# A change to a kernel

A Trainium2 kernel in Tile. Each change is traced through the code before it is run; then its result is given, and at the end why.

## The inputs

From the reference program:

~~~python
D_MODEL = 1024
BATCH = 1
SEQ = 512
DEPTH = 1
N_HEADS = 8
HEAD_DIM = 64
ATTN_WIDTH = N_HEADS * HEAD_DIM
MOBA_BLOCK = 256
MOBA_TOPK = 3
Q_BLOCK = 128
POOL_WINDOWS = (2, 4, 8, 16)
N_POOL_GROUPS = 4
POOL_WIDTH = D_MODEL // 2
POOL_GROUP = POOL_WIDTH // N_POOL_GROUPS
N_BUCKETS = 32
MAX_DISTANCE = 128
D_FF = 2816
CONV_WIDTH = 3
N_BRANCHES = 2
ALPHA = (2.0 * DEPTH) ** 0.25
BETA = (8.0 * DEPTH) ** -0.25
LN_EPS = 1e-5
IN_COLS = 3 * ATTN_WIDTH + POOL_WIDTH + N_BRANCHES * D_MODEL
NEG = -1e30
kernel_name = "hybrid_moba_pool_gated_deepnorm"
_drawn_inputs = setup_inputs
def setup_inputs(seed: int = 0) -> dict:
    key = jax.random.key(seed)
    ks = jax.random.split(key, 20)
    f32 = jnp.float32
    nrm = lambda k, shape, s: jax.random.normal(k, shape, f32) * s
    x = jax.random.normal(ks[0], (BATCH, SEQ, D_MODEL), f32)
    w_in = nrm(ks[1], (DEPTH, D_MODEL, IN_COLS), D_MODEL ** -0.5)
    col_scale = jnp.ones((IN_COLS,), f32).at[2 * ATTN_WIDTH:3 * ATTN_WIDTH].set(BETA)
    w_in = w_in * col_scale
    rel_bias = nrm(ks[2], (N_HEADS, N_BUCKETS), 0.5)
    w_pool_group = nrm(ks[3], (DEPTH, N_POOL_GROUPS, POOL_GROUP, POOL_GROUP), POOL_GROUP ** -0.5)
    pool_scale = 1.0 + nrm(ks[4], (DEPTH, POOL_WIDTH), 0.02)
    w_branch_attn = nrm(ks[5], (DEPTH, ATTN_WIDTH, D_MODEL), ATTN_WIDTH ** -0.5 * BETA)
    w_branch_pool = nrm(ks[6], (DEPTH, POOL_WIDTH, D_MODEL), POOL_WIDTH ** -0.5 * BETA)
    w_out = nrm(ks[7], (DEPTH, D_MODEL, D_MODEL), D_MODEL ** -0.5 * BETA)
    ln1_g = 1.0 + nrm(ks[8], (DEPTH, D_MODEL), 0.02)
    ln1_b = nrm(ks[9], (DEPTH, D_MODEL), 0.02)
    w_ffn_in = nrm(ks[10], (DEPTH, D_MODEL, 2 * D_FF), D_MODEL ** -0.5)
    conv_w = nrm(ks[11], (DEPTH, CONV_WIDTH, D_FF), CONV_WIDTH ** -0.5)
    conv_b = nrm(ks[12], (DEPTH, D_FF), 0.01)
    w_ffn_out = nrm(ks[13], (DEPTH, D_FF, D_MODEL), D_FF ** -0.5 * BETA)
    ln2_g = 1.0 + nrm(ks[14], (DEPTH, D_MODEL), 0.02)
    ln2_b = nrm(ks[15], (DEPTH, D_MODEL), 0.02)
    return {"x": x, "w_in": w_in, "rel_bias": rel_bias, "w_pool_group": w_pool_group,
            "pool_scale": pool_scale, "w_branch_attn": w_branch_attn, "w_branch_pool": w_branch_pool,
            "w_out": w_out, "ln1_g": ln1_g, "ln1_b": ln1_b, "w_ffn_in": w_ffn_in,
            "conv_w": conv_w, "conv_b": conv_b, "w_ffn_out": w_ffn_out,
            "ln2_g": ln2_g, "ln2_b": ln2_b}
def setup_inputs(seed=0):
    import zlib
    import numpy as np
    out = dict(_drawn_inputs(seed))
    spreads = {}
    factors = {'rel_bias': 8.0,
     'pool_scale': 25.232,
     'w_branch_attn': 3.195,
     'ln1_g': 2.857,
     'ln1_b': 2.706,
     'conv_b': 22.808,
     'ln2_g': 8.253,
     'ln2_b': 8.231}
    for name, (base, spread) in spreads.items():
        noise = np.random.default_rng([zlib.crc32(name.encode()), seed]).standard_normal(out[name].shape)
        drawn = base * np.exp(spread * noise) if base else spread * noise
        out[name] = __import__('jax').numpy.asarray(drawn.astype(out[name].dtype))
    for name, factor in factors.items():
        out[name] = (out[name] * factor).astype(out[name].dtype)
    return out
~~~

## The kernel

This version passes the check below.

~~~python
import math
from contextlib import ExitStack
import concourse.bass as bass
import concourse.tile as tile
from concourse import mybir
from concourse._compat import with_exitstack
F32 = mybir.dt.float32
F32R = mybir.dt.float32r
AF = mybir.ActivationFunctionType
ALU = mybir.AluOpType
PSUM = bass.MemoryType.PSUM
P = 128
S = 512
D = 1024
KT = D // P
NT = S // P
H = 8
DH = 64
DFF = 2816
NF = DFF // P
POOL_WINDOWS = (2, 4, 8, 16)
N_BUCKETS = 32
MAX_DISTANCE = 128
ALPHA = 2.0 ** 0.25
EPS = 1e-5
NEG = -1e30
STRIP = 640
PAD = 16
LEAD = 3
RING = 5
TMP = 4
PLAIN = (3, 2)
WARM = 7
KH = NF // 2
TAIL = 8
GSEVEN = 4
SEVEN = tuple(range(4, 18))
AHEAD = {"A": 4, "X": 5, "D": 6}
PRODUCTS = ("T3", "B11", "B21", "T1", "T2", "B22", "T4")
@with_exitstack
def layer_kernel(ctx: ExitStack, tc: tile.TileContext, xT, x, w_v, w_c, rel_bias, invcnt, w_group,
                 pscale, w_br, w_out, lnr, w_fi, convp, w_fo, out):
    nc = tc.nc
    const = ctx.enter_context(tc.tile_pool(name="const", bufs=1))
    wp = ctx.enter_context(tc.tile_pool(name="wp", bufs=1))
    edge = ctx.enter_context(tc.tile_pool(name="edge", bufs=1, side="right"))
    edge.tile([P, 8], F32, name="edge_t")
    actp = ExitStack()
    act = actp.enter_context(tc.tile_pool(name="act", bufs=1, side="right"))
    ps = ctx.enter_context(tc.tile_pool(name="ps", bufs=8, space=PSUM))
    dram = ctx.enter_context(tc.tile_pool(name="dram", bufs=1, space=bass.MemoryType.DRAM))
    def bank(name):
        return ps.tile([P, S], F32, tag="ps", name=name)
    def flip(v):
        (pst, pn), (_, n) = v.ap
        return bass.AP(tensor=v.tensor, offset=v.offset + P - 1, ap=[[pst, pn], [P, n // P], [-1, P]])
    def split(hi, lo, src, copy=None):
        if copy:
            copy(hi, src)
        else:
            nc.scalar.activation(hi, src, AF.Copy)
        state["lo"] = nc.vector.tensor_tensor(lo, src, hi.bitcast(F32), op=ALU.subtract)
        return state["lo"]
    pairs = S // P
    first = {"q": 0, "k": 4, "p": 8, "g": 12}
    chunks = [w_v[c] for c in range(4)]
    at = {}
    pair_of = {}
    def add(key, *tiles):
        at[key] = len(chunks)
        chunks.extend(tiles)
    def add_seven(key, *two):
        pair_of[key] = two
        for q in "AXDY":
            add((*key, q), (key, q))
    for j in PLAIN:
        add(("p", j), w_c[first["p"] + j])
    add_seven(("i", 0), w_c[first["p"]], w_c[first["p"] + 1])
    for p in range(pairs):
        add_seven(("i", 1 + p), w_c[first["q"] + p], w_c[first["k"] + p])
    fill = [("g", 8 * g + f) for f in range(GSEVEN) for g in range(2)]
    for n, j in fill:
        add((n, j), w_c[first[n] + j])
    for f in range(KT - 1):
        add(("br", f), w_br[f])
    for f in range(GSEVEN, KT):
        add_seven(("g", f), w_c[first["g"] + f], w_c[first["g"] + KT + f])
    add(("br", KT - 1), w_br[KT - 1])
    WO0 = len(chunks)
    chunks += [w_out[k * P:(k + 1) * P, :] for k in range(KT)]
    FI0 = len(chunks)
    for f in range(NF):
        if f in SEVEN:
            add_seven(("f", f), w_fi[2 * f], w_fi[2 * f + 1])
        else:
            add(("f", f, "a"), w_fi[2 * f])
            add(("f", f, "u"), w_fi[2 * f + 1])
    FO0 = len(chunks)
    chunks += [(p, c) for p in PRODUCTS for c in range((KH + 1) // 2)]
    ready = {}
    state = {"next": 0, "limit": WO0 - 1}
    def fetch(pool=None, early=None):
        i = state["next"]
        state["next"] = i + 1
        for q, ahead in AHEAD.items():
            while coming[q]:
                key = coming[q][0]
                n, f = key
                if not homes.get((n, q)) or at[n, f, q] > i + (ahead if q != "A" or (n, f - 1) in pair_of else 0):
                    break
                fetch_raw(coming[q].pop(0), q)
        if isinstance(chunks[i], tuple):
            ready[i] = (fetch_fo if i >= FO0 else fetch_seven)(i, *chunks[i])
            return
        raw = wp.tile([P, D], F32, tag="wraw", name=f"wraw{i}", bufs=3)
        if pool is None:
            hi = wp.tile([P, D], F32R, tag="whi", name=f"whi{i}", bufs=RING)
            lo = wp.tile([P, D], F32R, tag="wlo", name=f"wlo{i}", bufs=RING)
        else:
            hi = pool.tile([P, D], F32R, name=f"whi{i}")
            lo = pool.tile([P, D], F32R, name=f"wlo{i}")
        parts = 2 if early else 1
        for c in range(parts):
            sl = slice(c * (D // parts), (c + 1) * (D // parts))
            (nc.scalar if early else nc.sync).dma_start(raw[:, sl], chunks[i][:, sl])
            split(hi[:, sl], lo[:, sl], raw[:, sl], fast if early and c == 0 else None)
            if c == 0 and early:
                early()
        ready[i] = (hi, lo)
    raws = {}
    pending = []
    coming = {q: list(pair_of) for q in "DAX"}
    def araw(f):
        return wp.tile([P, D], F32, tag="wraw", name=f"araw{f}", bufs=3)
    homes = {(n, "A"): araw for n in "igf"}
    def fetch_raw(key, q):
        a, u = pair_of[key]
        r = raws[key, q] = homes[key[0], q](key[1])
        if q == "A":
            nc.sync.dma_start(r, a)
        elif q == "D":
            nc.sync.dma_start(r, u[:, S:])
        else:
            v = r.rearrange("p (a c) -> p a c", a=2)
            (pst, pn), (est, _) = u.ap
            nc.sync.dma_start(v, bass.AP(tensor=u.tensor, offset=u.offset, ap=[[pst, pn], [0, 2], [est, S]]))
            state["acc"] = nc.gpsimd.dma_start(
                v, bass.AP(tensor=a.tensor, offset=a.offset, ap=[[pst, pn], [u.offset + S - a.offset, 2], [est, S]]),
                accum_op=ALU.add)
    def fetch_seven(i, key, q):
        n = S if q == "D" else D
        raw = raws[key, "A" if q == "Y" else q]
        if q == "Y":
            for c, o in ((slice(0, S), raws[key, "X"][:, S:]), (slice(S, D), raw[:, :S])):
                nc.vector.tensor_tensor(raw[:, c], o, raw[:, c], op=ALU.add)
        hi = wp.tile([P, D], F32R, tag="whi", name=f"whi{i}", bufs=RING)[:, :n]
        lo = wp.tile([P, D], F32R, tag="wlo", name=f"wlo{i}", bufs=RING)[:, :n]
        split(hi, lo, raw)
        return hi, lo
    def half(name, sl):
        return w_fo[int(name[1]) - 1, 2 - int(name[2])][:, sl]
    def piece(c):
        return slice(c * D, min((c + 1) * D, KH * S))
    def fetch_fo(i, name, c):
        sl = piece(c)
        n = sl.stop - sl.start
        step = {"T3": "=B11", "B11": "+B12", "T1": "+B22", "T2": "+B21", "T4": None}
        if name in step:
            raw = tw[:, sl]
        else:
            raw = wp.tile([P, D], F32, tag="wraw", name=f"wraw{i}", bufs=3)[:, :n]
            nc.sync.dma_start(raw, half(name, sl))
        hi = wp.tile([P, D], F32R, tag="whi", name=f"whi{i}", bufs=RING)[:, :n]
        lo = wp.tile([P, D], F32R, tag="wlo", name=f"wlo{i}", bufs=RING)[:, :n]
        split(hi, lo, raw)
        then = step.get(name)
        if then and then[0] == "+":
            nc.gpsimd.dma_start(raw, half(then[1:], sl), accum_op=ALU.add)
        elif then:
            nc.sync.dma_start(raw, half(then[1:], sl))
        return hi, lo
    def weights(i):
        while state["next"] <= min(i + LEAD, state["limit"]):
            fetch()
        return ready[i]
    def mm3(out_, w, a, start, stop, pin=False, **kw):
        (wh, wl), (ah, al) = w, a
        ins = nc.tensor.matmul(out_, wh, ah, start=start, stop=False, **kw)
        if pin:
            tc.keep_in_program_order(ins)
        nc.tensor.matmul(out_, wh, al, start=False, stop=False, **kw)
        nc.tensor.matmul(out_, wl, ah, start=False, stop=stop, **kw)
    def split3(v, a):
        return tuple(t.rearrange("p (a c) -> p a c", a=a) for t in v)
    t1, t2 = slice(0, 256), slice(256, 512)
    k1, k2 = slice(0, 4), slice(4, 8)
    parts = ("nT1", "T3", "nT2", "T4")
    def flush():
        if pending:
            pending.pop()()
    def t_form(n, tt, b11, b12, b21, b22):
        if n in ("nT1", "T3"):
            v, a = {"nT1": (b11, b11), "T3": (b12, b22)}[n]
            nc.vector.tensor_tensor(v, a, b12, op=ALU.subtract)
        else:
            v, a = {"nT2": (b22, b11), "T4": (b21, b22)}[n]
            nc.vector.scalar_tensor_tensor(v, a, -1.0, v, op0=ALU.mult, op1=ALU.subtract)
        split(*tt[n], v)
    def s_mm(key, q, part, act_, b, start, pin=False):
        wh, wl = split3(weights(at[(*key, q)]), 4 if q == "D" else KT)
        for k in range(4):
            mm3(b, (wh[:, 4 * part + k, :], wl[:, 4 * part + k, :]), (act_[0][:, k, :], act_[1][:, k, :]),
                start and k == 0, k == 3, pin and k == 0, skip_group_check=not start)
    def seven(key, whole, tt, y, u, done, between=None):
        ba, bb, bc = (bank(f"s{q}{key[0]}{key[1]}") for q in "abc")
        chain, low, c11 = ba[:, 256:], bb[:, :256], bc[:, :256]
        def b_(k, t):
            return whole[0][:, k, t], whole[1][:, k, t]
        s_mm(key, "A", 0, b_(k1, t1), chain, True)
        nc.scalar.activation(y, chain, AF.Copy)
        s_mm(key, "A", 1, b_(k2, t1), c11, True)
        flush()
        s_mm(key, "X", 0, tt["T3"], low, True)
        nc.scalar.activation(u[:, t2], low, AF.Copy)
        s_mm(key, "Y", 0, tt["nT2"], chain, False)
        nc.scalar.activation(u[:, t1], chain, AF.Copy)
        s_mm(key, "D", 0, tt["T4"], low, False)
        nc.vector.tensor_tensor(u[:, t1], u[:, t1], low, op=ALU.add)
        if between:
            between()
        s_mm(key, "X", 1, tt["nT1"], chain, False, between)
        nc.vector.tensor_tensor(u[:, t2], u[:, t2], chain, op=ALU.add)
        state["add"] = nc.vector.tensor_tensor(ba[:, t1], y, c11, op=ALU.add)
        def close():
            s_mm(key, "Y", 1, b_(k2, t2), chain, False, between)
            done(ba, u)
        pending.append(close)
    def fast(hi, src):
        for copy, c in ((nc.vector.tensor_copy, slice(0, 192)), (first_copy, slice(192, 512))):
            copy(hi[:, c], src[:, c])
    def first_copy(hi, src):
        nc.scalar.activation(hi, src, AF.Copy)
    xT_hi = act.tile([P, KT, S], F32R, tag="actT_hi", name="xT_hi")
    xT_lo = act.tile([P, KT, S], F32R, tag="actT_lo", name="xT_lo")
    keepp = ExitStack()
    zT = keepp.enter_context(tc.tile_pool(name="keepz", bufs=1)).tile([P, 4, S], F32, name="zT")
    attn = ExitStack()
    av = attn.enter_context(tc.tile_pool(name="av", bufs=3, side="right", reuse_waits="tile"))
    strips = {}
    wg_raw = av.tile([P, 4, P], F32, tag="strip", name="wg_raw")
    pooling = ExitStack()
    pb = pooling.enter_context(tc.tile_pool(name="pb", bufs=1, side="right", reuse_waits="tile"))
    phase = ExitStack()
    pw = phase.enter_context(tc.tile_pool(name="pw", bufs=1, reuse_waits="tile"))
    pw.tile([P, 16], F32, name="pw_gap")
    ti = {n: tuple(pw.tile([P, 4, 256], F32R, name=f"i{n}_{q}") for q in ("hi", "lo")) for n in parts}
    pw.tile([P, 48], F32, name="pw_gap2")
    xr = [pw.tile([P, 4, S], F32, name=f"xr{n}") for n in range(2)]
    eps_t = const.tile([P, 1], F32, name="eps_t")
    nc.gpsimd.memset(eps_t, EPS)
    dummy = const.tile([P, 1], F32, name="dummy")
    nc.scalar.activation(dummy, eps_t, AF.Copy)
    warm = const.tile([P, S], mybir.dt.bfloat16, name="warm")
    nc.vector.memset(warm, 0.0)
    wb_ = bank("warm_ps")
    for i in range(WARM):
        nc.tensor.matmul(wb_, warm[:, :P], warm, start=True, stop=True)
    def load_x(kt, xk, c=slice(0, S), copy=None):
        state["x"] = nc.sync.dma_start(xk[:, c], xT[kt * P:(kt + 1) * P, c])
        state["xlo"] = split(xT_hi[:, kt, c], xT_lo[:, kt, c], xk[:, c], copy)
    for kt in range(KT):
        xk = xr[kt // 4][:, kt % 4, :]
        if kt == 0:
            load_x(kt, xk, slice(0, 256), nc.vector.tensor_copy)
            fetch(early=lambda: load_x(kt, xk, slice(256, 512), nc.vector.tensor_copy))
        else:
            load_x(kt, xk)
            if kt % 2 == 0:
                fetch()
    behind = ExitStack()
    behind.enter_context(tc.issue_after(state["x"].ins))
    rel = const.tile([H, N_BUCKETS], F32, name="rel")
    nc.sync.dma_start(rel, rel_bias)
    cinv = const.tile([P, PAD], F32, name="cinv")
    nc.sync.dma_start(cinv, bass.AP(tensor=invcnt.tensor, offset=invcnt.offset, ap=[[0, P], [1, PAD]]))
    psc = const.tile([P, 4], F32, name="psc")
    nc.sync.dma_start(psc, pscale)
    cvp = const.tile([P, NF, 4], F32, name="cvp")
    nc.sync.dma_start(cvp, convp)
    ident = const.tile([P, P], F32, name="ident")
    nc.gpsimd.memset(ident, 1.0)
    nc.gpsimd.affine_select(ident, ident, pattern=[[-1, P]], base=0, channel_multiplier=1,
                            compare_op=ALU.is_equal, fill=0.0)
    nc.sync.dma_start(wg_raw, w_group)
    wg_hi, wg_lo = (pb.tile([P, 4, P], F32R, name=f"wg_{q}") for q in ("hi", "lo"))
    split(wg_hi, wg_lo, wg_raw)
    behind.close()
    F_d = dram.tile([H, STRIP], F32, name="F_d")
    def load_strip(h):
        strips[h] = av.tile([P, S], F32, tag="strip", name=f"strip{h}")
        nc.gpsimd.dma_start(strips[h], bass.AP(tensor=F_d.tensor, offset=F_d.offset + h * STRIP,
                                               ap=[[1, P], [1, S]]))
    def make_table():
        F_sb = av.tile([P, S], F32, tag="strip", name="F_sb")
        neg = av.tile([P, S], F32, tag="strip", name="neg")
        nc.gpsimd.memset(neg[:H, :STRIP - S], NEG)
        (pst, pn), _ = rel.ap
        runs, lo_ = _bucket_runs(), 0
        while runs:
            b, n = runs.pop(0)
            step = 0
            if n == 1:
                while runs and runs[0] == [b + n, 1]:
                    step, n = -1, n + 1
                    runs.pop(0)
            at_ = rel.offset + b - step * (n - 1)
            nc.vector.tensor_copy(F_sb[:H, S - lo_ - n:S - lo_],
                                  bass.AP(tensor=rel.tensor, offset=at_, ap=[[pst, pn], [step, n]]))
            lo_ += n
        return F_sb, neg
    def write_table(F_sb, neg):
        nc.gpsimd.dma_start(F_d[:, :S], F_sb[:H, :])
        nc.gpsimd.dma_start(F_d[:, S:], neg[:H, :STRIP - S])
    vv = av.tile([P, NT, H * DH], F32, name="vv", bufs=1)
    bs = [bank(f"v{j}") for j in range(NT)]
    for kt in range(KT):
        wh, wl = split3(weights(kt // 2), 2)
        wh, wl = wh[:, kt % 2, :], wl[:, kt % 2, :]
        xs_ = [(xT_hi[:, kt, j * P:(j + 1) * P], xT_lo[:, kt, j * P:(j + 1) * P]) for j in range(NT)]
        last = kt == KT - 1
        if last:
            for j in range(NT):
                mm3(bs[j], xs_[j], (wh, wl), False, True)
                nc.scalar.activation(vv[:, j, :], bs[j], AF.Copy)
        else:
            for n, (a, b) in enumerate(((0, 0), (1, 0), (0, 1))):
                for j in range(NT):
                    nc.tensor.matmul(bs[j], xs_[j][a], (wh, wl)[b], start=kt == 0 and n == 0, stop=False)
    gslot = {}
    dif = {}
    Q1 = {}
    K1 = {}
    KL = {}
    def head(h, *behind):
        p, e = divmod(h, 2)
        own, oth = slice(e * DH, (e + 1) * DH), slice((1 - e) * DH, (2 - e) * DH)
        qb, kb = raw_q[p], raw_k[p]
        Q1[h] = av.tile([P, S], F32R, tag="q1", name=f"q1_{h}")
        K1[h] = av.tile([P, S], F32R, tag="k1", name=f"k1_{h}")
        KL[h] = av.tile([P, S], F32R, tag="kl", name=f"kl_{h}")
        with ExitStack() as held:
            for ins in behind:
                held.enter_context(tc.issue_after(ins.ins))
            nc.scalar.activation(K1[h][own, :], kb[own, :], AF.Copy, scale=-1.0)
            nc.vector.scalar_tensor_tensor(KL[h][own, :], kb[own, :], -1.0, K1[h][own, :].bitcast(F32),
                                           op0=ALU.mult, op1=ALU.subtract)
            nc.scalar.activation(flip(Q1[h][own, :]), qb[own, :], AF.Copy, scale=DH ** -0.5)
            nc.vector.scalar_tensor_tensor(flip(Q1[h][oth, :]), qb[own, :], DH ** -0.5,
                                           flip(Q1[h][own, :]).bitcast(F32), op0=ALU.mult, op1=ALU.subtract)
        for t in (K1[h], KL[h]):
            nc.sync.dma_start(t[oth, :].bitcast(F32), t[own, :].bitcast(F32))
    sums = {}
    def pool_sum(j, b, sign=1.0, eng=None):
        eng = eng or nc.gpsimd
        w = POOL_WINDOWS[j]
        pt = pb.tile([P, PAD + S], F32, tag="tmp", name=f"pt{j}", bufs=TMP)
        nc.gpsimd.memset(pt[:, :PAD], 0.0)
        nc.scalar.activation(pt[:, PAD:], b, AF.Copy, scale=sign)
        cur, sh = pt, 1
        while sh < w:
            nxt = pb.tile([P, PAD + S], F32, tag="tmp", name=f"pw{j}_{sh}", bufs=TMP)
            o = 2 * sh - 1
            eng.tensor_tensor(nxt[:, o:], cur[:, o:], cur[:, o - sh:PAD + S - sh], op=ALU.add)
            cur, sh = nxt, 2 * sh
        sums[j] = pt, cur
    def pool_dif(j, *behind):
        w = POOL_WINDOWS[j]
        pt, cur = sums.pop(j)
        with ExitStack() as held:
            for ins in behind:
                held.enter_context(tc.issue_after(ins.ins))
            d = pb.tile([P, S], F32, tag="tmp", name=f"dif{j}", bufs=TMP)
            nc.vector.scalar_tensor_tensor(d, cur[:, PAD:], 1.0 / w, pt[:, PAD:], op0=ALU.mult, op1=ALU.subtract)
            nc.vector.tensor_tensor(d[:, :w - 1], cur[:, PAD:PAD + w - 1], cinv[:, :w - 1], op=ALU.mult)
            nc.vector.tensor_tensor(d[:, :w - 1], d[:, :w - 1], pt[:, PAD:PAD + w - 1], op=ALU.subtract)
            dd = pb.tile([P, 2, S], F32R, tag="dif", name=f"difs{j}", bufs=2)
            dif[j] = dd[:, 0, :], dd[:, 1, :]
            split(*dif[j], d)
    def pool_out(j):
        b = bank(f"zb{j}")
        mm3(b, (wg_hi[:, j, :], wg_lo[:, j, :]), dif[j], True, True)
        nc.scalar.activation(zT[:, j, :], b, AF.Copy, scale=psc[:, j:j + 1])
    def in_tile(kind, j):
        wh, wl = split3(weights(at[kind, j]), KT)
        b = bank(f"{kind}{j}")
        for kt in range(KT):
            mm3(b, (wh[:, kt, :], wl[:, kt, :]), (xT_hi[:, kt, :], xT_lo[:, kt, :]), kt == 0, kt == KT - 1)
        if kind == "p":
            pool_sum(j, b, eng=nc.vector if j == PLAIN[0] else None)
        else:
            gslot[j] = gates[:, len(gslot), :]
            nc.vector.tensor_copy(gslot[j], b)
    with tc.issue_after(state["xlo"].ins):
        t_form(parts[0], ti, xr[0][:, :, t1], xr[0][:, :, t2], xr[1][:, :, t1], xr[1][:, :, t2])
    for n in parts[1:]:
        t_form(n, ti, xr[0][:, :, t1], xr[0][:, :, t2], xr[1][:, :, t1], xr[1][:, :, t2])
    with tc.issue_after(state["lo"].ins):
        table = make_table()
    homes["i", "X"] = lambda n: xr[0][:, n % 2 * 2:n % 2 * 2 + 2, :].rearrange("p a c -> p (a c)")
    homes["i", "D"] = lambda n: xr[1][:, n % 2, :]
    raw_q = {}
    raw_k = {}
    in_tile("p", PLAIN[0])
    pool_dif(PLAIN[0])
    in_tile("p", PLAIN[1])
    def heads_done(p, ba):
        raw_q[p] = av.tile([P, S], F32, tag="rq", name=f"rq{p}")
        state["copy"] = nc.scalar.activation(raw_q[p], ba, AF.Copy)
    Ps = {}
    nms = {}
    exps = {}
    PTs = {}
    offs = [0, P, 3 * P, 6 * P]
    def scores(h):
        if h + 2 < H:
            load_strip(h + 2)
        pp = aw.tile([P, 10 * P], F32, tag="pp", name=f"pp{h}")
        nm = aw.tile([P, NT], F32, tag="nm", name=f"nm{h}")
        rs = aw.tile([P, NT], F32, tag="rs", name=f"rs{h}")
        b01 = bank(f"sc{h}_01")
        dst = [b01[:, :2 * P], b01[:, 2 * P:], bank(f"sc{h}_2")[:, :3 * P], bank(f"sc{h}_3")]
        for i in range(NT):
            n = max(2, i + 1) * P
            q = slice(i * P, (i + 1) * P)
            nc.tensor.matmul(dst[i], Q1[h][:, q], K1[h][:, :n], start=True, stop=False)
            nc.tensor.matmul(dst[i], Q1[h][:, q], KL[h][:, :n], start=False, stop=True)
        for i in range(NT):
            n = (i + 1) * P
            nc.vector.tensor_tensor_reduce(out=pp[:, offs[i]:offs[i] + n], in0=dst[i][:, :n],
                                           in1=strips[h][:, S - n:], scale=1.0, scalar=-3.0e38,
                                           op0=ALU.add, op1=ALU.max, accum_out=nm[:, i:i + 1])
        nms[h] = nc.vector.tensor_scalar(nm, nm, -1.0, None, op0=ALU.mult)
        for i in range(NT):
            n = (i + 1) * P
            exps[h] = nc.scalar.activation(pp[:, offs[i]:offs[i] + n], pp[:, offs[i]:offs[i] + n], AF.Exp,
                                           bias=nm[:, i:i + 1], accum_out=rs[:, i:i + 1])
        nc.vector.reciprocal(rs, rs)
        for i in range(NT):
            n = (i + 1) * P
            nc.gpsimd.tensor_scalar(pp[:, offs[i]:offs[i] + n], pp[:, offs[i]:offs[i] + n], rs[:, i:i + 1], 1.0,
                                    op0=ALU.mult, op1=ALU.mult)
        Ps[h] = pp
    for n in range(1 + pairs):
        if n == 0:
            u, done = xr[1][:, 3, :], lambda ba, u: pool_sum(0, ba)
        else:
            u = raw_k[n - 1] = av.tile([P, S], F32, tag="rk", name=f"rk{n - 1}")
            done = lambda ba, u, p=n - 1: heads_done(p, ba)
        seven(("i", n), (xT_hi, xT_lo), ti, xr[1][:, 2, n % 2 * 256:n % 2 * 256 + 256], u, done)
        if n == 0:
            pool_dif(PLAIN[1], state["add"])
            with tc.issue_after(state["acc"].ins):
                write_table(*table)
        elif n == 1:
            pool_dif(0, state["add"])
            pool_sum(1, xr[1][:, 3, :], -1.0)
            for j in PLAIN:
                pool_out(j)
        elif n == 2:
            pool_dif(1, state["add"])
            with tc.issue_after(state["acc"].ins):
                load_strip(0)
                load_strip(1)
            head(0, state["add"], state["copy"])
        elif n == 3:
            pool_out(0)
            pool_out(1)
            head(1, state["add"], state["copy"])
            pooling.close()
            aw = attn.enter_context(tc.tile_pool(name="aw", bufs=3, side="right", reuse_waits="tile"))
            scores(0)
    phase.close()
    keep = keepp.enter_context(tc.tile_pool(name="keep", bufs=1, reuse_waits="tile"))
    gates = keep.tile([P, 2 * GSEVEN, S], F32, name="gates")
    oT = keep.tile([P, 4, S], F32, name="oT")
    zT_hi = keep.tile([P, 4, S], F32R, name="zT_hi")
    zT_lo = keep.tile([P, 4, S], F32R, name="zT_lo")
    ap = attn.enter_context(tc.tile_pool(name="ap", bufs=2, reuse_waits="tile"))
    toff = {0: 0, 1: S, 3: S + 3 * P, 2: 2 * S}
    def trans(h):
        pp = Ps[h]
        PT = ap.tile([P, 10 * P], F32, tag="PT", name=f"PT{h}")
        bk = [bank(f"tr{h}_{n}") for n in range(3)]
        for kb in (0, 1, 3, 2):
            o = toff[kb]
            for i in range(kb, NT):
                c = o + (i - kb) * P
                nc.tensor.transpose(bk[c // S][:, c % S:c % S + P], pp[:, offs[i] + kb * P:offs[i] + (kb + 1) * P],
                                    ident)
        nc.scalar.activation(PT[:, :S], flip(bk[0]), AF.Copy)
        nc.vector.tensor_copy(PT[:, S:2 * S], flip(bk[1]))
        nc.vector.tensor_copy(PT[:, 2 * S:], flip(bk[2][:, :2 * P]))
        PTs[h] = PT
    def pv(p):
        b = bank(f"ob{p}")
        for kb in range(NT):
            n = (NT - kb) * P
            for e in range(2):
                h = 2 * p + e
                nc.tensor.matmul(b[e * DH:(e + 1) * DH, kb * P:], vv[:, kb, h * DH:(h + 1) * DH],
                                 PTs[h][:, toff[kb]:toff[kb] + n], start=kb == 0, stop=kb == NT - 1)
        state["o"] = nc.scalar.activation(oT[:, p, :], b, AF.Copy)
    scores(1)
    for h in range(H):
        if h + 2 < H:
            head(h + 2, nms[h], exps[h])
        if h < H - 1:
            in_tile(*fill.pop(0))
            flush()
        if h + 2 < H:
            scores(h + 2)
        trans(h)
        if h >= 4:
            with tc.issue_after(nms[h].ins), tc.issue_after(exps[h].ins):
                split(zT_hi[:, h - 4, :], zT_lo[:, h - 4, :], zT[:, h - 4, :])
        if h == H - 1:
            in_tile(*fill.pop(0))
        if h % 2:
            pv(h // 2)
    attn.close()
    bra = ExitStack()
    bp = bra.enter_context(tc.tile_pool(name="bp", bufs=1, reuse_waits="tile"))
    oT_hi = bp.tile([P, 4, S], F32R, name="oT_hi")
    oT_lo = bp.tile([P, 4, S], F32R, name="oT_lo")
    more = bp.tile([P, 4, S], F32, name="more")
    for k in range(4):
        split(oT_hi[:, k, :], oT_lo[:, k, :], oT[:, k, :])
    gxs = ExitStack()
    gx = gxs.enter_context(tc.tile_pool(name="gx", bufs=1, reuse_waits="tile"))
    gx.tile([P, 16], F32, name="gx_gap")
    tg = {"nT1": tuple(gx.tile([P, 4, 256], F32R, name=f"gnT1_{q}") for q in ("hi", "lo"))}
    gx.tile([P, 304], F32, name="gx_gap2")
    qraw = [gx.tile([P, D], F32, name=f"quad{n}") for n in range(4)]
    for n in parts[1:]:
        tg[n] = tuple(gx.tile([P, 4, 256], F32R, name=f"g{n}_{q}") for q in ("hi", "lo"))
    quads = [t.rearrange("p (k t) -> p k t", k=4) for t in qraw]
    for n, (k, t) in enumerate(((k1, t1), (k1, t2), (k2, t1), (k2, t2))):
        nc.gpsimd.dma_start(quads[n], xT[k.start * P:k.stop * P, t].rearrange("(k p) t -> p k t", p=P))
    state["limit"] = WO0 - 1
    branch = {}
    mts = {}
    def br_mm(f, br, b=None, ks=range(4), pin=False):
        wh, wl = split3(weights(at["br", f]), KT)
        b = b or bank(f"br{f}_{br}")
        for k in ks:
            src = (zT_hi[:, k, :], zT_lo[:, k, :]) if br else (oT_hi[:, k, :], oT_lo[:, k, :])
            mm3(b, (wh[:, 4 * br + k, :], wl[:, 4 * br + k, :]), src, k == 0, k == 3, pin and k == ks[0])
        return b
    def merged(f, a, b):
        nc.gpsimd.tensor_tensor(a, b, a, op=ALU.add)
        mts[f] = a
    unused = [more[:, n, :] for n in range(4)]
    forms = list(parts)
    for f in range(KT - 1):
        if f < GSEVEN:
            with tc.issue_after(state["o"].ins):
                for g in range(2):
                    nc.scalar.activation(gslot[8 * g + f], gslot[8 * g + f], AF.Sigmoid)
        for br in (1, 0):
            b = br_mm(f, br)
            if f < GSEVEN:
                t = gslot[8 * br + f]
                nc.vector.tensor_tensor(t, t, b, op=ALU.mult)
            else:
                t = branch[f, br] = unused.pop(0)
                nc.scalar.activation(t, b, AF.Copy)
        if f < GSEVEN:
            merged(f, gslot[f], gslot[8 + f])
            unused.append(gslot[8 + f])
        if f and forms:
            t_form(forms[0], tg, *quads)
            forms.pop(0)
            if not forms:
                homes["g", "X"] = lambda f: qraw[1 + 2 * (f % 2)]
                homes["g", "D"] = lambda f: qraw[2][:, f % 2 * S:(f % 2 + 1) * S]
    def gate_done(f, ba, u):
        if f < KT - 1:
            for br, v, scale in ((0, ba, 1.0), (1, u, -1.0)):
                nc.scalar.activation(v, v, AF.Sigmoid, scale=scale)
                nc.vector.tensor_tensor(branch[f, br], branch[f, br], v, op=ALU.mult)
            merged(f, branch[f, 0], branch[f, 1])
        else:
            for br, v, scale in ((0, ba, 1.0), (1, u, -1.0)):
                gslot[8 * br + f] = unused.pop(0)
                nc.scalar.activation(gslot[8 * br + f], v, AF.Sigmoid, scale=scale)
    last_bank = []
    def first_half():
        last_bank.append(br_mm(KT - 1, 1, None, range(2), True))
    for f in range(GSEVEN, KT):
        if f == KT - 1:
            state["limit"] = WO0 + RING - 1
        own = slice(f % 2 * 256, f % 2 * 256 + 256)
        seven(("g", f), (xT_hi, xT_lo), tg, zT[:, 0, own], qraw[0][:, f % 2 * S:(f % 2 + 1) * S],
              lambda ba, u, f=f: gate_done(f, ba, u), first_half if f == KT - 1 else None)
    bz = br_mm(f, 1, last_bank[0], range(2, 4), True)
    flush()
    gxs.close()
    ext = actp.enter_context(tc.tile_pool(name="ext", bufs=1, side="right"))
    mx_hi = act.tile([P, KT, S], F32R, tag="actT_hi", name="mx_hi")
    mx_lo = act.tile([P, KT, S], F32R, tag="actT_lo", name="mx_lo")
    for k in range(KT - 1):
        split(mx_hi[:, k, :], mx_lo[:, k, :], mts[k])
    for br, b in ((1, bz), (0, br_mm(f, 0, pin=True))):
        nc.vector.tensor_tensor(gslot[8 * br + f], gslot[8 * br + f], b, op=ALU.mult)
    merged(f, gslot[f], gslot[8 + f])
    split(mx_hi[:, f, :], mx_lo[:, f, :], mts[f])
    bra.close()
    keepp.close()
    hw = ctx.enter_context(tc.tile_pool(name="hw", bufs=1, reuse_waits="tile"))
    xs = hw.tile([P, NT, D], F32, name="xs")
    for i in range(NT):
        nc.gpsimd.dma_start(xs[:, i, :], x[i * P:(i + 1) * P, :])
    def ln_rows(r):
        t = hw.tile([P, 2, D], F32, tag="lnb", name=f"lnb{r}")
        nc.gpsimd.dma_start(t, bass.AP(tensor=lnr.tensor, offset=lnr.offset + r * D, ap=[[0, P], [D, 2], [1, D]]))
        nc.gpsimd.tensor_scalar(t[:, 0, :], t[:, 0, :], -0.5, None, op0=ALU.mult)
        return t
    lnb = ln_rows(0)
    ypool = ctx.enter_context(tc.tile_pool(name="ypool", bufs=1, reuse_waits="tile"))
    ytiles = [ypool.tile([P, S], F32, name=f"y{j}") for j in range(2)]
    hp = ExitStack()
    hTp = hp.enter_context(tc.tile_pool(name="hTp", bufs=1, reuse_waits="tile"))
    hT_hi = hTp.tile([P, KT, S], F32R, name="hT_hi")
    hT_lo = hTp.tile([P, KT, S], F32R, name="hT_lo")
    hr = ExitStack()
    hraw = hr.enter_context(tc.tile_pool(name="hr", bufs=1, reuse_waits="tile")).tile([P, KT, S], F32, name="hraw")
    st = const.tile([P, NT, 4, 6], F32, name="st")
    mv = const.tile([P, NT, 2], F32, name="mv")
    rstd = const.tile([P, NT, 2], F32, name="rstd")
    def add_residual(i, c0, c1, b):
        sl = xs[:, i, c0:c1]
        nc.vector.scalar_tensor_tensor(sl, sl, ALPHA, b, op0=ALU.mult, op1=ALU.add)
        for q in range(c0 // 256, c1 // 256):
            nc.vector.bn_stats(st[:, i, q, :], xs[:, i, q * 256:(q + 1) * 256])
    def moments(i):
        mu, var = mv[:, i, 0:1], mv[:, i, 1:2]
        nc.vector.bn_aggr(mv[:, i, :], st[:, i].rearrange("p a b -> p (a b)"))
        nc.scalar.activation(rstd[:, i, 0:1], var, AF.Sqrt, bias=eps_t)
        shifted = st[:, i, 0, 0:1]
        nc.vector.tensor_scalar(shifted, var, EPS, None, op0=ALU.add)
        return mu, shifted
    def invert(i, var, pin=lambda ins: ins):
        r, t = rstd[:, i, 0:1], rstd[:, i, 1:2]
        pin(nc.vector.reciprocal(r, r))
        pin(nc.vector.scalar_tensor_tensor(t, r, var, r, op0=ALU.mult, op1=ALU.mult))
        pin(nc.vector.scalar_tensor_tensor(t, t, 3.0, r, op0=ALU.subtract, op1=ALU.mult))
        return t
    def centre(i, c, mu):
        return nc.vector.scalar_tensor_tensor(xs[:, i, c], xs[:, i, c], mu, lnb[:, 0, c],
                                              op0=ALU.subtract, op1=ALU.mult)
    def rescale(i, c, r):
        return nc.vector.scalar_tensor_tensor(xs[:, i, c], xs[:, i, c], r, lnb[:, 1, c], op0=ALU.mult, op1=ALU.add)
    left, right, most, rest = (slice(a, b) for a, b in ((0, 512), (512, D), (512, 768), (768, D)))
    def scale_out(i):
        mu, var = moments(i)
        centre(i, slice(0, D), mu)
        r = invert(i, var)
        nc.scalar.activation(xs[:, i, :], xs[:, i, :], AF.Copy, scale=r)
        nc.gpsimd.dma_start(out[i * P:(i + 1) * P, :], xs[:, i, :], accum_op=ALU.add)
    def share_out(i):
        mu, var = moments(i)
        centre(i, slice(0, D), mu)
        r = invert(i, var)
        nc.scalar.activation(xs[:, i, right], xs[:, i, right], AF.Copy, scale=r)
        rescale(i, left, r)
        nc.gpsimd.tensor_tensor(xs[:, i, right], xs[:, i, right], lnb[:, 1, right], op=ALU.add)
    def finish(i):
        pin = tc.keep_in_program_order
        mu, var = moments(i)
        pin(centre(i, right, mu))
        r = invert(i, var, pin)
        nc.scalar.activation(xs[:, i, rest], xs[:, i, rest], AF.Copy, scale=r)
        pin(centre(i, left, mu))
        nc.gpsimd.tensor_tensor(xs[:, i, rest], xs[:, i, rest], lnb[:, 1, rest], op=ALU.add)
        pin(rescale(i, left, r))
        pin(rescale(i, most, r))
    def ln1_vec(i, wb):
        for n in range(2):
            add_residual(i, n * 512, (n + 1) * 512, wb[n])
        mu, var = moments(i)
        for c in (left, right):
            centre(i, c, mu)
        r = invert(i, var)
        for c in (left, right):
            rescale(i, c, r)
    def ln1_T(i):
        for n in range(2):
            b = bank(f"ht{i}_{n}")
            for k in range(4):
                kt = 4 * n + k
                nc.tensor.transpose(b[:, k * P:(k + 1) * P], xs[:, i, kt * P:(kt + 1) * P], ident)
            b = b.rearrange("p (a c) -> p a c", a=4)
            split(hT_hi[:, 4 * n:4 * n + 4, i * P:(i + 1) * P], hT_lo[:, 4 * n:4 * n + 4, i * P:(i + 1) * P], b)
            nc.scalar.activation(hraw[:, 4 * n:4 * n + 4, i * P:(i + 1) * P], b, AF.Copy)
    def wo_mm(wb, i, k):
        wh, wl = ready[WO0 + k]
        t = slice(i * P, (i + 1) * P)
        for n in range(2):
            c = slice(n * 512, (n + 1) * 512)
            mm3(wb[n], (mx_hi[:, k, t], mx_lo[:, k, t]), (wh[:, c], wl[:, c]), k == 0, k == KT - 1)
    wb = {i: [bank(f"wo{i}_{n}") for n in range(2)] for i in range(2)}
    for k in range(KT):
        while state["next"] < min(WO0 + KT, WO0 + k + 1 + LEAD):
            fetch(ext if state["next"] >= WO0 + RING else None)
        for i in range(2):
            wo_mm(wb[i], i, k)
    ln1_vec(0, wb[0])
    ln1_vec(1, wb[1])
    wb[2] = [bank(f"wo2_{n}") for n in range(2)]
    for k in range(KT):
        wo_mm(wb[2], 2, k)
    ln1_T(0)
    ln1_T(1)
    ln1_vec(2, wb[2])
    wb[3] = [bank(f"wo3_{n}") for n in range(2)]
    for k in range(KT):
        wo_mm(wb[3], 3, k)
        if k < RING:
            state["limit"] = FI0 + k
            fetch()
    ln1_vec(3, wb[3])
    def fi_mm(j, b, t):
        wh, wl = split3(weights(at["f", j // 2, "au"[j % 2]]), KT)
        for kt in range(KT):
            mm3(b[:, t], (wh[:, kt, :], wl[:, kt, :]), (hT_hi[:, kt, t], hT_lo[:, kt, t]), kt == 0, kt == KT - 1)
    def gated(j, a, u, sign=None):
        y = ytiles[j % 2]
        nc.scalar.activation(y, a, AF.Identity, bias=cvp[:, j, 3:4], scale=cvp[:, j, 2:3])
        nc.vector.scalar_tensor_tensor(y[:, 1:], a[:, :S - 1], cvp[:, j, 1:2], y[:, 1:], op0=ALU.mult, op1=ALU.add)
        nc.vector.scalar_tensor_tensor(y[:, 2:], a[:, :S - 2], cvp[:, j, 0:1], y[:, 2:], op0=ALU.mult, op1=ALU.add)
        nc.scalar.activation(y, y, AF.Gelu)
        if sign:
            nc.vector.scalar_tensor_tensor(fT[:, j, :], y, sign, u, op0=ALU.mult, op1=ALU.mult)
        else:
            nc.vector.tensor_tensor(fT[:, j, :], y, u, op=ALU.mult)
    def side(kh, c, t):
        return fT[:, kh * KH + c.start:kh * KH + c.stop, t]
    def side_split(n, c, src):
        split(sd[n][0][:, c, :], sd[n][1][:, c, :], src)
    def rd(c):
        return rb if c.start == 8 else ra[:, c, :]
    actp.close()
    fw = ctx.enter_context(tc.tile_pool(name="fw", bufs=1, side="right", reuse_waits="tile"))
    fT = fw.tile([P, NF, S], F32, name="fT")
    spp = ExitStack()
    sp = spp.enter_context(tc.tile_pool(name="sp", bufs=1, side="right", reuse_waits="tile"))
    tt = {n: tuple(sp.tile([P, 4, 256], F32R, name=f"{n}_{q}") for q in ("hi", "lo"))
          for n in ("nT1", "T3", "nT2", "T4")}
    sp.tile([P, 48], F32, name="sp_gap")
    NC = (KH + 1) // 2
    cuts = [slice(k, min(k + 4, KH)) for k in range(0, KH, 4)]
    hb = {}
    for j in range(RING):
        hb[j] = bank(f"fi{j}")
        fi_mm(j, hb[j], t1)
        if j == 0:
            ln1_T(2)
        elif j == RING - 2:
            ln1_T(3)
    for j in range(RING):
        state["limit"] = FI0 + RING + j
        fi_mm(j, hb[j], t2)
        if j % 2:
            gated(j // 2, hb[j - 1], hb[j])
    for n in parts:
        t_form(n, tt, *(hraw[:, k, t] for k in (k1, k2) for t in (t1, t2)))
    state["limit"] = len(chunks) - 1
    hr.close()
    xus = ExitStack()
    xu = xus.enter_context(tc.tile_pool(name="xu", bufs=1, reuse_waits="tile"))
    homes["f", "X"] = lambda f: xu.tile([P, D], F32, tag="xraw", name=f"xraw{f}", bufs=2)
    homes["f", "D"] = lambda f: xu.tile([P, S], F32, tag="draw", name=f"draw{f}", bufs=2)
    last = max(SEVEN)
    for f in range(RING // 2, last + 1):
        if f in SEVEN:
            y = xu.tile([P, 256], F32, tag="p1", name=f"p1f{f}", bufs=2)
            seven(("f", f), (hT_hi, hT_lo), tt, y, fT[:, f, :], lambda ba, u, f=f: gated(f, ba, u, -1.0))
            continue
        for j in range(max(RING, 2 * f), 2 * f + 2):
            hb[j] = bank(f"fi{j}")
            fi_mm(j, hb[j], slice(0, S))
            flush()
        gated(f, hb[2 * f], hb[2 * f + 1])
    spread = []
    for f in range(last + 1, NF):
        for j in range(2 * f, 2 * f + 2):
            hb[j] = bank(f"fi{j}")
            fi_mm(j, hb[j], slice(0, S))
            if pending:
                pending.pop()()
                xus.close()
                spp.close()
                sq = ctx.enter_context(tc.tile_pool(name="sq", bufs=1, side="right", reuse_waits="tile"))
                tw = sq.tile([P, KH * S], F32, name="tw")
                sd = [tuple(sq.tile([P, KH, 256], F32R, name=f"sd0_{q}") for q in ("hi", "lo"))]
                rb = sq.tile([P, 3, 256], F32, name="rb")
                ra = hw.tile([P, 8, 256], F32, tag="lnb", name="ra")
                pieces = list(range(NC))
                early = list(cuts)
            elif pieces:
                c = piece(pieces.pop(0))
                nc.sync.dma_start(tw[:, c], half("B22", c))
                nc.gpsimd.dma_start(tw[:, c], half("B12", c), accum_op=ALU.add)
        gated(f, hb[2 * f], hb[2 * f + 1])
        if early:
            c = early.pop(0)
            nc.vector.tensor_tensor(rd(c), side(0, c, t1), side(0, c, t2), op=ALU.subtract)
            side_split(0, c, rd(c))
            spread.append(c)
        for c in list(spread):
            if f >= KH + c.stop - 1 and (f > last + 1):
                spread.remove(c)
                nc.vector.tensor_tensor(side(0, c, t2), side(1, c, t2), side(0, c, t2), op=ALU.subtract)
                nc.vector.scalar_tensor_tensor(rd(c), side(1, c, t2), -1.0, rd(c),
                                               op0=ALU.mult, op1=ALU.subtract)
    assert not pieces and not early and not spread
    nc.scalar.activation(dummy, cvp[:, 0, :1], AF.Sqrt, bias=eps_t, scale=0.0)
    hp.close()
    fp = ctx.enter_context(tc.tile_pool(name="fp", bufs=1, reuse_waits="tile"))
    sd.append(tuple(fp.tile([P, KH, 256], F32R, name=f"sd1_{q}") for q in ("hi", "lo")))
    def prep_b22(c):
        nc.vector.scalar_tensor_tensor(rd(c), rd(c), -1.0, side(1, c, t1), op0=ALU.mult, op1=ALU.subtract)
        side_split(1, c, rd(c))
    prep = [lambda c: side_split(1, c, side(0, c, t1)),
            lambda c: side_split(0, c, side(1, c, t1)),
            lambda c: side_split(1, c, side(0, c, t2)),
            lambda c: side_split(0, c, rd(c)),
            prep_b22,
            lambda c: side_split(0, c, side(1, c, t2)),
            None]
    def operands(n, i, k):
        wh, wl = ready[FO0 + n * NC + k // 2]
        o = (k % 2) * S
        t = slice(i * P, (i + 1) * P)
        h, l = sd[n % 2]
        return (h[:, k, t], l[:, k, t]), wh[:, o:o + S], wl[:, o:o + S]
    def fo_mm(n, b, i, k, start, stop, c=slice(0, S), skip=False):
        a, wh, wl = operands(n, i, k)
        mm3(b, a, (wh[:, c], wl[:, c]), start, stop, skip_group_check=skip)
    def product(n, bs, start=True):
        for k in range(KH):
            if k % 2 == 0:
                weights(FO0 + n * NC + k // 2)
            if prep[n] and k % 4 == 1:
                prep[n](cuts[k // 4])
            for i in range(2):
                fo_mm(n, bs[i], i, k, start and k == 0, k == KH - 1, skip=not start)
    def gather(i, c0, c1, b, sign, first, last):
        sl = xs[:, i, c0:c1]
        if first:
            nc.vector.scalar_tensor_tensor(sl, sl, ALPHA, b, op0=ALU.mult,
                                           op1=ALU.add if sign > 0 else ALU.subtract)
        else:
            nc.vector.tensor_tensor(sl, sl, b, op=ALU.add if sign > 0 else ALU.subtract)
        if last:
            for q in range(c0 // 256, c1 // 256):
                nc.vector.bn_stats(st[:, i, q, :], xs[:, i, q * 256:(q + 1) * 256])
    def gather_all(bs, *parts):
        for i in range(2):
            for row, col, sign, first, last in parts:
                gather(2 * row + i, col * S, (col + 1) * S, bs[i], sign, first, last)
    def store(i):
        for eng, cs in ((nc.sync, left), (nc.scalar, right)):
            eng.dma_start(out[i * P:(i + 1) * P, cs], xs[:, i, cs])
    bank_a, bank_d, bank_e = ([bank(f"fo{q}{i}") for i in range(2)] for q in "ade")
    bank_b = [bank(f"fob{i}") for i in range(2)]
    product(0, bank_e)
    gather_all(bank_e, (1, 0, -1, True, False))
    gather(3, S, D, bank_e[1], 1, True, False)
    product(1, bank_a)
    gather_all(bank_a, (0, 1, 1, True, False))
    product(2, bank_b)
    gather_all(bank_b, (0, 1, 1, False, True))
    product(3, bank_d)
    gather_all(bank_d, (1, 0, -1, False, False))
    product(4, bank_a, False)
    gather_all(bank_a, (0, 0, -1, True, False), (1, 0, -1, False, True))
    gather(2, S, D, bank_a[0], 1, True, False)
    gather(3, S, D, bank_a[1], 1, False, False)
    product(5, bank_d, False)
    lnb = ln_rows(2)
    for i in range(2):
        nc.sync.dma_start(out[i * P:(i + 1) * P, :], lnb[:, 1, :])
    gather_all(bank_d, (0, 0, -1, False, True))
    for i in range(2):
        scale_out(i)
    cut = [bank(f"fo_cut{c}") for c in range(2)]
    def last_mm(k, c):
        fo_mm(6, cut[c][:, :256], 1, k, k == 0, k == KH - 1, slice(c * 256, (c + 1) * 256))
    kc = KH - TAIL
    for k in range(KH):
        if k % 2 == 0:
            weights(FO0 + 6 * NC + k // 2)
        fo_mm(6, bank_e[0], 0, k, False, k == KH - 1, skip=True)
        if k < kc:
            last_mm(k, 0)
            last_mm(k, 1)
    gather(2, S, D, bank_e[0], 1, False, True)
    share_out(2)
    store(2)
    for c in range(2):
        for k in range(kc, KH):
            last_mm(k, c)
        gather(3, S + c * 256, S + c * 256 + 256, cut[c][:, :256], 1, False, True)
    finish(3)
    store(3)
def _bucket_runs():
    b = _bucket_of_dist()
    runs = []
    for v in b:
        if runs and runs[-1][0] == v:
            runs[-1][1] += 1
        else:
            runs.append([int(v), 1])
    return runs
def _bucket_of_dist():
    import numpy as np
    n = np.arange(S)
    max_exact = N_BUCKETS // 2
    nf = np.maximum(n, 1).astype(np.float64)
    large = max_exact + np.floor(np.log(nf / max_exact) / math.log(MAX_DISTANCE / max_exact)
                                 * (N_BUCKETS - max_exact) + 1e-9).astype(np.int64)
    return np.where(n < max_exact, n, np.minimum(large, N_BUCKETS - 1))
def kernel(x, w_in, rel_bias, w_pool_group, pool_scale, w_branch_attn, w_branch_pool, w_out, ln1_g, ln1_b,
           w_ffn_in, conv_w, conv_b, w_ffn_out, ln2_g, ln2_b):
    import numpy as np
    import concourse.bacc as bacc
    from concourse.bass_utils import run_bass_kernel_spmd
    c = np.ascontiguousarray
    x2 = np.asarray(x)[0]
    wi = np.asarray(w_in)[0]
    def cols(w):
        k, n = w.shape
        return c(w.reshape(k // P, P, n // P, P).transpose(2, 1, 0, 3)).reshape(n // P, P, k)
    fi = np.asarray(w_ffn_in)[0]
    fi = np.stack([fi[:, :DFF].reshape(D, NF, P), fi[:, DFF:].reshape(D, NF, P)], axis=2).reshape(D, 2 * DFF)
    fo = np.asarray(w_ffn_out)[0]
    arrays = {
        "xT": c(x2.T),
        "x": c(x2),
        "w_v": c(wi[:, 1024:1536].reshape(4, 2, P, 512).transpose(0, 2, 1, 3)).reshape(4, P, D),
        "w_c": cols(np.concatenate([wi[:, :1024], wi[:, 1536:]], axis=1)),
        "rel_bias": np.asarray(rel_bias),
        "invcnt": (1.0 / np.arange(1, PAD + 1, dtype=np.float32)).reshape(1, PAD),
        "w_group": c(np.asarray(w_pool_group)[0].transpose(1, 0, 2)),
        "pscale": c(np.asarray(pool_scale)[0].reshape(4, P).T),
        "w_br": cols(np.concatenate([np.asarray(w_branch_attn)[0], np.asarray(w_branch_pool)[0]], axis=0)),
        "w_out": c(np.asarray(w_out)[0]),
        "lnr": c(np.stack([np.asarray(a)[0] for a in (ln1_g, ln1_b, ln2_g, ln2_b)])),
        "w_fi": cols(fi),
        "convp": c(np.concatenate([np.asarray(conv_w)[0], np.asarray(conv_b)], axis=0)
                   .reshape(4, NF, P).transpose(2, 1, 0)),
        "w_fo": c(fo.reshape(2, KH, P, 2, S).transpose(0, 3, 2, 1, 4)).reshape(2, 2, P, KH * S),
    }
    nc = bacc.Bacc("TRN2", target_bir_lowering=False, num_devices=1)
    args = {n: nc.dram_tensor(f"in_{n}", a.shape, mybir.dt.from_np(a.dtype), kind="ExternalInput").ap()
            for n, a in arrays.items()}
    out = nc.dram_tensor("out_0", (S, D), F32, kind="ExternalOutput").ap()
    with tile.TileContext(nc, schedule_with_timeline_sim=True) as tc:
        layer_kernel(tc, out=out, **args)
    r = run_bass_kernel_spmd(nc, [{f"in_{n}": a for n, a in arrays.items()}], core_ids=[0])
    return r.results[0]["out_0"].reshape(1, S, D)
~~~

## The check

Each version is built for the chip and then run in the instruction-level simulator with its race detector on. The run must end, and the outputs must be finite and agree with the reference within bounds. A version can fail by a data race, a semaphore race, a deadlock, NaN or inf, wrong values, a read of memory that it has not written, or a refusal by the build. The simulator fills memory that was never written with NaN and refuses most reads of bytes that still belong to an earlier tile. Tile gives a tile its slot at its first write; tiles of one tag take their slots in the order in which the code first writes them, while other ready work may be reordered; a deadlock over slots is found when the kernel is built.

## Change 1, to the kernel above

~~~diff
--- before.py
+++ after.py
@@ -106,6 +106,8 @@
             while coming[q]:
                 key = coming[q][0]
                 n, f = key
+                if (n, f, q) == ("i", 1, "X"):
+                    ahead = 3
                 if not homes.get((n, q)) or at[n, f, q] > i + (ahead if q != "A" or (n, f - 1) in pair_of else 0):
                     break
                 fetch_raw(coming[q].pop(0), q)
@@ -370,7 +372,7 @@
         while sh < w:
             nxt = pb.tile([P, PAD + S], F32, tag="tmp", name=f"pw{j}_{sh}", bufs=TMP)
             o = 2 * sh - 1
-            eng.tensor_tensor(nxt[:, o:], cur[:, o:], cur[:, o - sh:PAD + S - sh], op=ALU.add)
+            state["sum"] = eng.tensor_tensor(nxt[:, o:], cur[:, o:], cur[:, o - sh:PAD + S - sh], op=ALU.add)
             cur, sh = nxt, 2 * sh
         sums[j] = pt, cur
     def pool_dif(j, *behind):
@@ -379,10 +381,11 @@
         with ExitStack() as held:
             for ins in behind:
                 held.enter_context(tc.issue_after(ins.ins))
-            d = pb.tile([P, S], F32, tag="tmp", name=f"dif{j}", bufs=TMP)
-            nc.vector.scalar_tensor_tensor(d, cur[:, PAD:], 1.0 / w, pt[:, PAD:], op0=ALU.mult, op1=ALU.subtract)
-            nc.vector.tensor_tensor(d[:, :w - 1], cur[:, PAD:PAD + w - 1], cinv[:, :w - 1], op=ALU.mult)
-            nc.vector.tensor_tensor(d[:, :w - 1], d[:, :w - 1], pt[:, PAD:PAD + w - 1], op=ALU.subtract)
+            d, x_ = cur[:, PAD:], pt[:, PAD:]
+            nc.vector.tensor_tensor(d[:, :w - 1], d[:, :w - 1], cinv[:, :w - 1], op=ALU.mult)
+            nc.vector.scalar_tensor_tensor(d[:, w - 1:], d[:, w - 1:], 1.0 / w, x_[:, w - 1:], op0=ALU.mult,
+                                           op1=ALU.subtract)
+            nc.vector.tensor_tensor(d[:, :w - 1], d[:, :w - 1], x_[:, :w - 1], op=ALU.subtract)
             dd = pb.tile([P, 2, S], F32R, tag="dif", name=f"difs{j}", bufs=2)
             dif[j] = dd[:, 0, :], dd[:, 1, :]
             split(*dif[j], d)
@@ -411,6 +414,8 @@
     raw_q = {}
     raw_k = {}
     in_tile("p", PLAIN[0])
+    behind_sum = ExitStack()
+    behind_sum.enter_context(tc.issue_after(state["sum"].ins))
     pool_dif(PLAIN[0])
     in_tile("p", PLAIN[1])
     def heads_done(p, ba):
@@ -458,16 +463,18 @@
             done = lambda ba, u, p=n - 1: heads_done(p, ba)
         seven(("i", n), (xT_hi, xT_lo), ti, xr[1][:, 2, n % 2 * 256:n % 2 * 256 + 256], u, done)
         if n == 0:
-            pool_dif(PLAIN[1], state["add"])
+            behind_sum.close()
             with tc.issue_after(state["acc"].ins):
                 write_table(*table)
         elif n == 1:
+            pool_out(PLAIN[0])
+            pool_dif(PLAIN[1], state["add"])
             pool_dif(0, state["add"])
             pool_sum(1, xr[1][:, 3, :], -1.0)
-            for j in PLAIN:
-                pool_out(j)
+            add1 = state["add"]
         elif n == 2:
-            pool_dif(1, state["add"])
+            pool_out(PLAIN[1])
+            pool_dif(1, add1)
             with tc.issue_after(state["acc"].ins):
                 load_strip(0)
                 load_strip(1)
~~~

### Trace

Step 1. The diff, hunk by hunk.
- H1, `fetch`: `ahead = 3` for key ("i", 1) of queue "X". It moves one load and its accumulate into `xr[0][:, 2:4, :]`.
- H2, `pool_sum`: stores the add's handle in `state["sum"]`.
- H3, `pool_dif`: the `dif{j}` tile (tag "tmp", 4 slots) goes. `d` is now `cur[:, PAD:]`, in place, in another order.
- H4: `behind_sum` opens `issue_after(state["sum"].ins)` before `pool_dif(3)`.
- H5: the scope closes after `seven(("i", 0))`. `pool_dif(2)` moves to n == 1, `pool_out(3)` goes in front of it, `pool_out(2)` moves to n == 2, and `pool_dif(1)` there waits behind `add1` (tags "tmp", "dif"; `zb` banks).

Step 2. H1: is the X load still recorded before `raws[key, "X"]` is read? Chunk numbers: v 0..3, p3 = 4, p2 = 5, i0 A, X, D, Y = 6, 7, 8, 9, and i1 = 10, 11, 12, 13. The v loop fetches through 6, while `homes["i", "X"]` is absent. In `in_tile("p", 3)`, `weights(4)` runs `fetch` with i = 7. Key i0 passes (7 <= 12). Key i1 now gives 11 > 10, so it breaks, where before 11 <= 12 went on. In `in_tile("p", 2)`, i = 8 gives 11 > 11 false, and the load is made. Its reader is chunk 11, three fetches later. The changed `ahead` persists only in that `while`: i2 has X = 15 > 11 and stops. The `for` resets it to 5, so i2 loads at i = 10 as before, after chunk 9 (Y of i0) has read the same home. The i1 home is the other half of `xr[0]`, last read by `t_form`, traced earlier. The `state["acc"]` used at n == 0 is still i2's, since `weights(9)` fetches through 12.

Step 3. H2: the handle stored last in `pool_sum(3)` is the sh = 8 add, on `nc.vector` since `j == PLAIN[0]`. H4 takes it before pools on GpSimd overwrite the name.

Step 4. H3, values. For w = 16, the last add writes `nxt[:, 15:]`, so columns 16..527, all of `d`, are written. For w = 2, `o` is 1, which also covers them. The code first scales columns 0..w-2 by `cinv`, then makes columns w-1..511 `d/w - x`, then subtracts x from the head. The two ranges are disjoint and each old value is read once. Column w-1 has w terms, so 1/w is right. For w = 16 the ranges are 15 and 497 columns; for w = 2 they are 1 and 511. The results equal the old ones.

Step 5. H3, hazards. Can an in-place write harm its own reads? Each instruction's output range is exactly its first input's, and each has two SBUF tensor inputs. The Trainium skill on VectorE says that 2x_2P splits one source over both read ports, which is what breaks shifted overlaps; two-tensor ops lack that mode, and here there is no shift. All are fp32 in SBUF from partition 0, so the start quadrants agree. The tail read after the add and the split's reads are accesses to the same tile, for which Tile generates semaphores. `cur` has no other reader: `sums.pop(j)` gives the only reference, and `cur` is never `pt` because every w >= 2.

Step 6. "tmp" slots, four, first-write order: pt3, 3_1, 3_2, 3_4, 3_8, pt2, 2_1, 2_2, 2_4, pt0, 0_1, pt1, 1_1, 1_2.
- 3_8 takes the slot of 3_1, which died with 3_2. Then pt3 and 3_8 live.
- pt2 and 2_1 take the other two. 2_2 waits for pt3 or 3_8, that is for `pool_dif(3)`. Does that wait on GpSimd's later work? It needs the `cinv` load and a free "dif" slot, both independent of 2_2. No cycle.
- With 3's pair gone, 2_4 fits, and pt2 and 2_4 stay live longer, now until n == 1.
- `flush()` within `seven(("i", 1))` runs `pool_sum(0)`: pt0 and 0_1 bring the total to exactly four, and neither needs a fifth.
- pt1 needs `pool_dif(2)` or `pool_dif(0)` finished. Both are traced before it.
This is the tightest count, and the removed `dif` tile is what makes it fit.

Step 7. Does `pool_dif(2)` behind n = 1's `state["add"]` close a circle? That add needs `y`, `c11` and matmuls on chunks 10, 11 and 13. These need weight tiles, the i1 X accumulate on GpSimd (traced before `pool_sum(2)`), and the `ti` forms. None needs a slot of "tmp" from pt1 on. The pt1 memset on GpSimd lacks a slot until the dif is done, but the accumulates for chunks 10..13 were traced before it and depend on no "tmp" tile.

Step 8. "dif", two slots: difs3, difs2, difs0, difs1. difs0 needs `pool_out(3)`, now traced before it. difs1 needs `pool_out(2)`, traced immediately before `pool_dif(1)` at n == 2. Each `pool_out` reads its own `dif[j]` after the split that wrote it: 3 at n = 1, 2 at n = 2, 0 and 1 at n = 3. `pooling.close()` still follows all four.

Step 9. H4 scope. Could the sum wait for an instruction held behind it? Held ones are VectorE instructions traced later: `pool_dif(3)`, the split of chunk 8 and later chunks, and seven 0's adds. The sum needs p3's bank, `pt3` and a slot freed by 3_2, all traced before. Chunks 4..7 were fetched outside the scope. The context closes after `seven` returns, with no inner context left open, so nesting holds. GpSimd and sync DMAs in it get no edge.

Step 10. `add1` is bound at n == 1 from seven 1's add, which VectorE runs before `pool_dif(1)`; an earlier anchor only loosens order. pt1 and 1_2 are written by `pool_sum(1)` from `xr[1][:, 3, :]`, complete after seven 0's adds into `u`. `state["copy"]` for `head(0)` is untouched.

Step 11. PSUM: after seven n = 2, three banks are pending and `zb2` adds one, less than eight. The n = 1 point now has one `zb` instead of two. SBUF: tile shapes and `bufs` do not grow.

Step 12. No fault was found. The riskiest new access is pt0/0_1 taking the last two "tmp" slots while pt2 and 2_4 remain live. It is closed by `d, x_ = cur[:, PAD:], pt[:, PAD:]`, which needs no fifth slot, and by `pool_dif(PLAIN[1], state["add"])` being traced before `pool_sum(1, ...)`. What remains is a scheduling deadlock that the printed lines do not show. The forecast is a pass.

Verdict before the run: it passes the check (chance of passing: 88 in 100).

### Result

The version passed the check.

## Why change 1 passed

A near version deadlocked:

~~~text
DeadlockException: Deadlock detected!
Tile pw2_2_424 (needed by I-425, InstTensorTensor from kernel.py::375) is waiting for a slot of tag 'tmp' of pool 'pb' (bufs=4); all of that tag's slots are held by pt2_419, pt3_377, pw2_1_422, pw3_8_386.
Tile wraw27_1068 (needed by I-1071, InstDMACopy from kernel.py::127) is waiting for a slot of tag 'wraw' of pool 'wp' (bufs=3); all of that tag's slots are held by araw3_593, araw4_731, wraw26_1049.
Tile strip3_1131 (needed by I-1132, InstDMACopy from kernel.py::303) is waiting for a slot of tag 'strip' of pool 'av' (bufs=3); all of that tag's slots are held by strip0_820, strip1_822, strip2_970.
[cut]
~~~

From that version to this one:

~~~diff
--- before.py
+++ after.py
@@ -382,8 +382,9 @@
             for ins in behind:
                 held.enter_context(tc.issue_after(ins.ins))
-            d = pb.tile([P, S], F32, tag="tmp", name=f"dif{j}", bufs=TMP)
-            nc.vector.scalar_tensor_tensor(d, cur[:, PAD:], 1.0 / w, pt[:, PAD:], op0=ALU.mult, op1=ALU.subtract)
-            nc.vector.tensor_tensor(d[:, :w - 1], cur[:, PAD:PAD + w - 1], cinv[:, :w - 1], op=ALU.mult)
-            nc.vector.tensor_tensor(d[:, :w - 1], d[:, :w - 1], pt[:, PAD:PAD + w - 1], op=ALU.subtract)
+            d, x_ = cur[:, PAD:], pt[:, PAD:]
+            nc.vector.tensor_tensor(d[:, :w - 1], d[:, :w - 1], cinv[:, :w - 1], op=ALU.mult)
+            nc.vector.scalar_tensor_tensor(d[:, w - 1:], d[:, w - 1:], 1.0 / w, x_[:, w - 1:], op0=ALU.mult,
+                                           op1=ALU.subtract)
+            nc.vector.tensor_tensor(d[:, :w - 1], d[:, :w - 1], x_[:, :w - 1], op=ALU.subtract)
             dd = pb.tile([P, 2, S], F32R, tag="dif", name=f"difs{j}", bufs=2)
             dif[j] = dd[:, 0, :], dd[:, 1, :]
@@ -416,4 +417,5 @@
     behind_sum = ExitStack()
     behind_sum.enter_context(tc.issue_after(state["sum"].ins))
+    pool_dif(PLAIN[0])
     in_tile("p", PLAIN[1])
     def heads_done(p, ba):
@@ -463,5 +465,4 @@
         if n == 0:
             behind_sum.close()
-            pool_dif(PLAIN[0], state["add"])
             with tc.issue_after(state["acc"].ins):
                 write_table(*table)
@@ -469,9 +470,10 @@
             pool_out(PLAIN[0])
             pool_dif(PLAIN[1], state["add"])
+            pool_dif(0, state["add"])
             pool_sum(1, xr[1][:, 3, :], -1.0)
+            add1 = state["add"]
         elif n == 2:
             pool_out(PLAIN[1])
-            pool_dif(0, state["add"])
-            pool_dif(1, state["add"])
+            pool_dif(1, add1)
             with tc.issue_after(state["acc"].ins):
                 load_strip(0)
~~~

The tag "tmp" has four slots. After the sums of pool tile 3, `pt3` and `pw3_8` stay live until `pool_dif(PLAIN[0])` has read them. `pt2` and `pw2_1` take the other two slots, so `pw2_2` must wait for that call.

The rule is the stated one on slots: tiles of one tag are first written in the order of the code. In the near version, `pool_dif(PLAIN[0], state["add"])` stood after `in_tile("p", PLAIN[1])` and `seven(("i", 0), ...)`. Its `d` was also a "tmp" tile. So `dif3` stood behind `pw2_2` and `pw2_4`, while `pw2_2` waited for the slots that only the call filling `dif3` could free. The message names exactly these holders: `pt2_419, pt3_377, pw2_1_422, pw3_8_386`. The waits on "wraw" and "strip" are likely consequences.

Two edits bear on that circle here. `pool_dif(PLAIN[0])` is traced before `in_tile("p", PLAIN[1])`, and `d, x_ = cur[:, PAD:], pt[:, PAD:]` takes no slot. The starting kernel kept `dif3` but had the early placement, and it passed, so the early placement is enough at `pw2_2`. Whether the in-place form alone would save the late placement is not run.

The in-place form is needed later in any case: `pt2`, `pw2_4`, `pt0` and `pw0_1` fill all four slots before `pool_dif(PLAIN[1], state["add"])`.

On a chip. No chip run of this version is shown, and a pass in the simulator leaves that open.

The trace in hindsight. The forecast was right. Step 6 decided it: it counts `pt3`, `pw3_8`, `pt2` and `pw2_1` as the four holders, which the near version's message confirms, and has `pw2_2` wait for `pool_dif(3)`. Its "No cycle" holds because that call is now traced earlier and needs no "tmp" tile. Step 12 ranked the later point with `pt0` and `pw0_1` as the riskiest, whereas the near version stalled earlier, at `pw2_2`; the in-place line it quoted is needed at the later point, while at `pw2_2` the early placement is enough. The pass settles, for the build, the doubt about the scheduler left open in step 12, and the questions about circles in steps 7 and 9.

To carry over. When the call that frees a tag's slots is moved later, list the live tiles at each first write of that tag, and check that the freeing call neither needs a tile of the same tag while all of that tag's slots are held nor stands behind a tile that is waiting for it.
